# A change to a kernel

A Trainium2 kernel in raw Bass. Each change is traced through the code before it is run; then its result is given, and at the end why.

## The inputs

From the reference program:

~~~python
D_MODEL = 1024
BATCH = 1
SEQ = 256
DEPTH = 1
N_ATTN_HEADS = 8
SUB_HEAD_DIM = 64
V_HEAD_DIM = 2 * SUB_HEAD_DIM
ATTN_WIDTH = N_ATTN_HEADS * V_HEAD_DIM
ROPE_THETA = 10000.0
Q_BLOCK = 128
LAMBDA_BASE = 0.8
LAMBDA_AMP = 0.6
LAMBDA_RATE = 0.3
LRU_WIDTH = 1024
LRU_BLOCKS = 8
LRU_BLOCK_DIM = LRU_WIDTH // LRU_BLOCKS
CONV_WIDTH = 4
CONV_PAD_LEFT = (CONV_WIDTH - 1) // 2
CONV_PAD_RIGHT = CONV_WIDTH - 1 - CONV_PAD_LEFT
LRU_C = 8.0
N_DIRECTIONS = 2
N_GATED_BRANCHES = 2
PROJ_WIDTH = 3 * ATTN_WIDTH + 2 * LRU_WIDTH + N_GATED_BRANCHES * D_MODEL
SPLIT_POINTS = (ATTN_WIDTH, 2 * ATTN_WIDTH, 3 * ATTN_WIDTH,
                3 * ATTN_WIDTH + LRU_WIDTH, 3 * ATTN_WIDTH + 2 * LRU_WIDTH)
N_GROUPS = 4
EXPERTS_PER_GROUP = 4
N_EXPERTS = N_GROUPS * EXPERTS_PER_GROUP
TOP_K_IN_GROUP = 2
EXPERT_HIDDEN = 512
TOKEN_BLOCK = 128
RMS_EPS = 1e-6
DEPTH_2 = 2
HEAD_DIM = 64
N_HEADS = 4
BRANCH_WIDTH = N_HEADS * HEAD_DIM
N_BRANCHES = 4
MLA_Q_RANK = 192
MLA_V_DIM = 64
def setup_inputs(seed=0):
    out = dict(first_inputs(seed))
    for name, value in second_inputs(seed + 1).items():
        if name != "x":
            out[name + "_2"] = value
    return out
def setup_inputs(seed=0):
    import zlib
    import numpy as np
    out = dict(_drawn_inputs(seed))
    spreads = {}
    factors = {'q_norm_gain': 4.316,
     'k_norm_gain': 2.798,
     'lambda_k2': 5.161,
     'lru_ba': 8.0,
     'lru_bi': 5.261,
     'b_group_router': 4.428,
     'b_expert_router': 3.267,
     'mla_q_norm_2': 8.0,
     'mla_kv_norm_2': 8.0,
     'nsa_pos_2': 4.771,
     'nsa_b1_2': 8.0,
     'nsa_b2_2': 8.0,
     'b_merge_2': 8.0}
    for name, (base, spread) in spreads.items():
        noise = np.random.default_rng([zlib.crc32(name.encode()), seed]).standard_normal(out[name].shape)
        drawn = base * np.exp(spread * noise) if base else spread * noise
        out[name] = __import__('jax').numpy.asarray(drawn.astype(out[name].dtype))
    for name, factor in factors.items():
        out[name] = (out[name] * factor).astype(out[name].dtype)
    return out
~~~

## The kernel

This version passes the check below. Parts that the changes do not touch are left out, as marked.

~~~python
import math
from contextlib import ExitStack
import numpy as np
import concourse.bass as bass
from concourse import mybir
P = 128
SEQ = 256
NT = SEQ // P
D = 1024
NC = D // P
PROJ = 7168
HEADS = 8
# ... lines 13 to 32 left out
SLOT = 2048
DENSE, SPARSE, MEDIUM = 3, 12, 4
# ... lines 35 to 60 left out
    def __init__(self, eng, sem, base=0):
        self.eng, self.sem, self.base, self.n = eng, sem, base, 0
    def done(self, instruction):
        instruction.then_inc(self.sem, 1)
        self.n += 1
        return instruction
# ... lines 67 to 69 left out
def two_blocks(nc, w, out, dbg=None):
# ... lines 71 to 73 left out
    with ctx:
        def sb(name, shape, dt=f32):
            return ctx.enter_context(nc.sbuf_tensor(name, shape, dt))
        def sem(name):
            return ctx.enter_context(nc.semaphore(name))
# ... lines 79 to 88 left out
        x_tm = sb("x_tokens", [P, NT, D])
# ... lines 90 to 97 left out
        with ExitStack() as overlay:
# ... lines 99 to 103 left out
            picked = [[over(f"picked_{half}{b}", SLOT)[:, :].rearrange("p (c t) -> p c t", c=NC)
                       for half in ("high", "low")] for b in range(2)]
        with ExitStack() as overlay:
            over("moe_scratch_again", 7 * SLOT, f32)
            pair_rows = over("pair_rows", 2 * SLOT, f32)[:, :].rearrange("p (t z n) -> p t z n", t=NT, z=2)
        pairs = nc.dram_tensor("pairs", (2 * SEQ, D), f32, kind="Internal").ap()
# ... lines 110 to 136 left out
        block_free = [sem(f"block_free{p}") for p in range(2)]
# ... lines 138 to 188 left out
        prep_dve = sem("prepared_dve")
        gates_ready = sem("branch_gates")
        bias_halved = sem("merge_bias_halved")
        l_scores = sem("l_scores")
        l_logs = sem("l_logs")
        l_shift = sem("l_shift")
        l_exp = sem("l_exp")
        l_turned = sem("l_turned")
        l_copied = sem("l_copied")
        l_pv = sem("l_pv")
        l_out = sem("l_out")
        out_ready, stored = sem("out_ready"), sem("stored")
        hid_hi = sem("hidden_high")
        up_rows = sem("first_up_rows")
        hid_rows = sem("first_hidden_rows")
        hid_lo = sem("hidden_low")
        counting = sem("count_constants")
        xn_split = sem("xn_split")
        chosen = sem("experts_chosen")
        counted = sem("places_counted")
        ordered = sem("experts_ordered")
        one_hot = sem("one_hot")
        gathered = sem("gathered")
        picked_hi = sem("picked_high")
        picked_lo = sem("picked_low")
        place_mm = sem("place_products")
        placed = sem("places_ready")
        s_silu = sem("sparse_silu")
        s_hid = sem("sparse_hidden")
        s_turn = sem("sparse_turned")
        s_hi = sem("sparse_hidden_high")
        s_lo = sem("sparse_hidden_low")
        s_out = sem("sparse_out")
        scattered = [sem(f"scattered{b}") for b in range(2)]
        pairs_clear = sem("pairs_clear")
        zeroed = sem("pairs_zeroed")
        rows_in = sem("pair_rows_in")
        tiles, blocks = [], []
        def k_major(m, k0, c0, n=512):
            return m[k0:k0 + 512, c0:c0 + n].rearrange("(k p) n -> p k n", p=P)
        def matrix(m, order, n_last=512):
            for j in order:
                n = n_last if j == order[-1] else 512
                for h in range(2):
                    tiles.append((k_major(m, 512 * h, 512 * j, n), n))
        T_IN = 0
        w_in = w["w_in"][0]
        matrix(w_in, [6, 7, 8, 9, 0, 1, 2, 3, 4, 5, 10, 11, 12, 13])
        T_LRUO = len(tiles)
        matrix(w["w_lru_o"][0], [0, 1])
        T_ATTNO = len(tiles)
        matrix(w["w_attn_o"][0], [0, 1])
        T_OUT = len(tiles)
        OUT_ORDER = [(0, 0), (1, 0), (0, 1), (1, 1)]
        tiles += [(k_major(w["w_out"][0], 512 * h, 512 * j), 512) for j, h in OUT_ORDER]
        T_MOE = len(tiles)
        tiles += [(None, 512)] * (6 * EXPERTS)
        T_LAYERS = len(tiles)
        COLUMN_BLOCKS = [0, 1, 5, 6, 4, 2, 3]
        for j in COLUMN_BLOCKS:
            tiles += [(None, min(512, PROJ2 - 512 * j))] * 2
        tiles += [(None, 512)] * 28
        def raw_slot(i):
            n = i - SMALL_AT[0]
            return n % (RAW_SLOTS + len(MORE_RAW)) if 0 <= n < T_LAYERS - 4 - SMALL_AT[0] else i % RAW_SLOTS
        def earlier_in_slot(i):
            return [n for n in range(i) if raw_slot(n) == raw_slot(i)]
        def raw_tile(i, n=512):
            at = raw_slot(i)
            return raw[:, at, 0:4 * n] if at < RAW_SLOTS else slot(MORE_RAW[at - RAW_SLOTS])[:, 0:4 * n]
        def raw_landed(eng, i, r=0):
            eng.wait_ge(raw_ready[raw_slot(i)], 16 * (len(earlier_in_slot(i)) + 1) + r * (16 // RAW_SLOTS))
# ... lines 261 to 309 left out
        def low(dve, i, r=0, parts=(0, 1)):
            n = tiles[i][1]
            for part in parts:
                cols = slice(2 * n * part, 2 * n * part + 2 * n)
                dve.wait_ge(hi_ready, split_halves(i, r) + part + 1)
                dve.tensor_tensor(lo_tile(i)[:, half_at(part, n)], raw_tile(i, n)[:, cols],
                                  hi_tile(i)[:, half_at(part, n)].bitcast(f32), ALU.subtract).then_inc(lo_ready, 1)
        def block_read(eng, g):
            eng.wait_ge(block_free[g % 2], g // 2 + 1)
# ... lines 319 to 324 left out
        def norm_act(act, k, t):
            nc.scalar.activation(tm(5)[:, t, :], x_tm[:, t, :], ACT.Square, accum_out=n_ss[:, t:t + 1])\
# ... lines 327 to 334 left out
        def norm_dve(dve, k, t):
            scale_dve(dve, k, t)
            dve.tensor_scalar(xn[:, t, :], x_tm[:, t, :], n_rs[:, t:t + 1], None, ALU.mult).then_inc(src_ready, 1)
# ... lines 338 to 399 left out
        def block_start(pe, g, rb=0):
            if g >= 2:
                pe.wait_ge(block_free[g % 2], g // 2 + rb)
# ... lines 403 to 463 left out
        def rows_out(j, t):
            return bank(2 * j + t), x_tm[:, t, 512 * j:512 * j + 512]
# ... lines 466 to 517 left out
        def free_both(dve, count):
            dve.wait_ge(x_rows, count)
            for p in range(2):
                dve.nop().then_inc(block_free[p], 1)
# ... lines 522 to 620 left out
        def first_act(act):
# ... lines 622 to 634 left out
            def read_block(g):
                act.wait_ge(tile_used, halves_of(2 * g + 2))
                src = pair(g)
                if g < 2:
                    nc.scalar.activation(slot(0)[:, g * 1024:(g + 1) * 1024], src, ACT.Copy)\
                        .then_inc(block_free[g % 2], 1)
                elif g < 4:
                    nc.scalar.activation(slot(1)[:, (g - 2) * 1024:(g - 1) * 1024], src, ACT.Gelu_apprx_tanh)\
                        .then_inc(block_free[g % 2], 1)
                elif g < 10:
# ... lines 645 to 648 left out
                    nc.scalar.activation(dst[:, :, n:n + 512], src.rearrange("p (t n) -> p t n", t=NT), ACT.Copy)\
                        .then_inc(block_free[g % 2], 1)
                else:
# ... lines 652 to 658 left out
                    last.then_inc(block_free[g % 2], 1)
# ... lines 660 to 771 left out
        def first_dve(dve):
# ... lines 773 to 777 left out
            def lows(n):
                for _ in range(n):
                    low(dve, half[0] // 2, parts=(half[0] % 2,))
# ... lines 781 to 1000 left out
        def gate_product(dve, g):
# ... lines 1002 to 1004 left out
            if g < 16:
                block_read(dve, 12 + g % 2)
                dve.scalar_tensor_tensor(m, slot(9)[:, n:n + 1024], 1.0, pair(g), ALU.add, ALU.mult)\
                    .then_inc(block_free[g % 2], 1)
            else:
                t = slot(7)[:, n:n + 1024]
                dve.scalar_tensor_tensor(t, slot(8)[:, n:n + 1024], 1.0, pair(g), ALU.add, ALU.mult)\
                    .then_inc(block_free[g % 2], 1)
                block_read(dve, g)
                dve.tensor_tensor(m, m, t, ALU.add).then_inc(merged_ready, 1)
        M0, B0 = T_MOE, T_MOE // 2
# ... lines 1016 to 1025 left out
            if len(dims) == 1:
                return a
            names = "abcd"[:len(dims)]
            return a.rearrange(f"p ({' '.join(names)}) -> p {' '.join(names)}", **dict(zip(names, dims)))
        g_dif, g_exp = scratch(2, 4), scratch(2, 4)
        e_dif, e_exp = scratch(2), scratch(2)
        w_top = [scratch(2), scratch(2)]
        cs = slot(1)[:, 0:NT * EXPERTS]
        cs_rank = slot(1)[:, 32:32 + NT * EXPERTS].rearrange("p (t r) -> p t r", t=NT)
        place_rank = slot(1)[:, 64:64 + NT * EXPERTS].rearrange("p (t r) -> p t r", t=NT)
        second_rank = slot(1)[:, 96:96 + NT * EXPERTS].rearrange("p (t r) -> p t r", t=NT)
        along, across = slot(1)[:, 128:256], slot(1)[:, 256:257]
        tie_row, row_of = slot(1)[:, 257:273], slot(1)[:, 273:275]
        half_row = slot(1)[:, 275:276]
        silu_n, hid_n, hidT_n = (slot(1)[:, a:a + 256] for a in (512, 768, 1024))
        picked_plain = [fm(7), fm(8)]
        below, ones = mid_hi[:, 6, 0:P], mid_hi[:, 6, P:2 * P]
        sel_r = mid_lo[:, 6, 0:NT * EXPERTS].rearrange("p (t e) -> p t e", t=NT)
        rows_r = mid_lo[:, 6, 32:32 + 2 * NT * EXPERTS].rearrange("p (t r z) -> p t r z", t=NT, z=2)
        one_hots = [m[:, 4:6, :] for m in (mid_hi, mid_lo)]
        y_stage = [tm(11)[:, b, :] for b in range(2)]
        def gate_at(i):
            return M0 + 6 if i == 0 else M0 + 4 + 6 * i if i < MEDIUM else SMALL_AT[i - MEDIUM]
        def up_at(i):
            return gate_at(i) + 2
        def down_at(i):
            if i < MEDIUM:
                return M0 + 14 + 6 * i if i < MEDIUM - 1 else M0 + 30
            j = i - MEDIUM
            return SMALL_AT[j] + 6 - j % 2
        def group_of(i):
            return i // 2 if i < MEDIUM else 2 + (i - MEDIUM) // 4
        def slots_of(i):
# ... lines 1059 to 1071 stand in the diff
            for k in (0, 2):
                half_ready(pe, i, k)
            for s in range(4):
                for k in range(4):
                    for q, (a, b) in enumerate(passes(act_hi, act_lo, i)):
                        last = pe.matmul(pair(g)[:, s * SEQ:(s + 1) * SEQ], b[:, k * 512 + s * P:k * 512 + (s + 1) * P],
                                         a[:, 4 + k, :], start=False, stop=(k == 3 and q == 2), skip_group_check=True)
                if s == 1:
                    last.then_inc(up_rows, 1)
            last.then_inc(tile_used, 2)
        def down_tile(pe, i, g, c0=0, halves=False, k0=0, k1=4):
            if k0 == 0:
                block_start(pe, g)
            for k in range(k0, k1):
                if halves and k % 2 == 0:
                    pe.wait_ge(hid_lo, k // 2 + 1)
                half_ready(pe, i, k)
                for t in range(NT):
                    for q, (a, b) in enumerate(passes(mid_hi, mid_lo, i)):
                        last = pe.matmul(pair(g)[:, t * 512:(t + 1) * 512], a[:, c0 + k, t * P:(t + 1) * P],
                                         b[:, k * 512:(k + 1) * 512], start=(k == 0 and q == 0),
                                         stop=(k == 3 and q == 2))
                half_used(last, k)
        def item_tile(pe, i, out, k0, a_hi, a_lo, cols, first, final):
            for k in range(4):
                half_ready(pe, i, k)
                for q, (a, b) in enumerate(passes(a_hi, a_lo, i)):
                    last = pe.matmul(out, a[:, k0 + k, cols], b[:, k * 512:(k + 1) * 512],
                                     start=(first and k == 0 and q == 0), stop=(final and k == 3 and q == 2))
                half_used(last, k)
        def small_tile(pe, i, out, stationary, first, final):
            raw_landed(pe, i)
            for k in range(4):
# ... lines 1105 to 1142 left out
        def gather_chunk(pe, q, c):
# ... lines 1144 to 1159 left out
            if c == 3:
                for i in members(q):
                    n = slots_of(i).stop - slots_of(i).start
                    for at in range(0, P, n):
                        for t in range(NT):
                            last = pe.matmul(bank(7)[at:at + n, 64 + 2 * i:66 + 2 * i],
                                             one_hots[q % 2][:, t, slots_of(i)].bitcast(f32),
                                             rows_r[:, t, DENSE + i, :].bitcast(f32), start=(t == 0), stop=(t == 1),
# ... lines 1168 to 1226 left out
        def item_down(pe, i):
            pe.wait_ge(s_lo, i + 1)
            for n in range(2):
                if i:
                    pe.wait_ge(s_out, 2 * i - 1 + n)
                else:
                    pe.wait_ge(block_free[1], DB_DOWN[0] // 2 + 1)
                item_tile(pe, down_at(i) + n, bank(2 + n), 0, mid_hi, mid_lo, slice(0, P), True, True)
        def moe_pe(pe):
            def dense_tile(d, part, h, k0=0, k1=4):
                if part == "d":
                    if h == 0 and k0 == 0:
                        pe.wait_ge(hid_lo, d + 2)
                    return down_tile(pe, D_DOWN[d][h], DB_DOWN[d] + h, hidden_at(d), k0=k0, k1=k1)
                if (d, part, h, k0) == (1, "u", 0, 0):
                    pe.wait_ge(s_out, 2 * MEDIUM)
                i, g = (D_GATE[d][h], DB_GATE[d]) if part == "g" else (D_UP[d][h], DB_UP[d])
                feature_tile(pe, i, g, h, act_hi, act_lo, k0=k0, k1=k1)
            for t in range(NT):
                turn_late_pe(pe, 2, xn, t)
            first_routed_tile(pe, M0, B0, 2)
            second_routed_tile(pe, M0 + 1, B0)
            count_places(pe)
            feature_tile(pe, M0 + 2, B0 + 1, 0, act_hi, act_lo)
            up_tile_by_rows(pe, M0 + 3, B0 + 1)
            down_tile(pe, D_DOWN[0][0], DB_DOWN[0], halves=True)
            for c in range(2):
                gather_chunk(pe, 0, c)
            down_tile(pe, D_DOWN[0][1], DB_DOWN[0] + 1)
            for c in range(2, 4):
                gather_chunk(pe, 0, c)
            for i in range(MEDIUM):
# ... lines 1259 to 1262 left out
                if i == 0:
                    pe.wait_ge(block_free[0], DB_DOWN[0] // 2 + 1)
                else:
                    pe.wait_ge(s_silu, i)
                item_tile(pe, gate_at(i), bank(0), 0, *picked[q % 2], cols, True, False)
                if after:
                    gather_chunk(pe, after, 0)
                if i:
                    turn_hidden(pe, i - 1)
                if i % 2 == 0:
                    pe.wait_ge(picked_lo, 4 * q + 4)
                item_tile(pe, gate_at(i) + 1, bank(0), 4, *picked[q % 2], cols, False, True)
                if after:
                    gather_chunk(pe, after, 1)
                if i:
                    pe.wait_ge(s_hid, i)
                item_tile(pe, up_at(i), bank(1), 0, *picked[q % 2], cols, True, False)
                if after:
                    gather_chunk(pe, after, 2)
                item_tile(pe, up_at(i) + 1, bank(1), 4, *picked[q % 2], cols, False, True)
                if after:
                    gather_chunk(pe, after, 3)
                if i:
                    item_down(pe, i - 1)
            pe.wait_ge(s_silu, MEDIUM)
            pe.wait_ge(s_hid, MEDIUM)
            dense_tile(1, "g", 0)
            turn_hidden(pe, MEDIUM - 1)
            dense_tile(1, "g", 1)
            item_down(pe, MEDIUM - 1)
            for i in range(MEDIUM, SPARSE):
                beside, *more = AMID_TILES[i - MEDIUM]
                small_gate_up(pe, i)
                dense_tile(*beside, 0, 2)
                turn_small(pe, i)
                dense_tile(*beside, 2, 4)
                for tile in more:
# ... lines 1300 to 1306 stand in the diff
                    last = token_rows(pe, D_DOWN[DENSE][n], DB_DOWN[DENSE] + n, 0, t, mid_hi, mid_lo, halves=1,
                                      c0=hidden_at(DENSE))
                if t == 0:
                    last.then_inc(out_rows, 1)
        def dense_silu(act, d):
            g = DB_GATE[d]
            act.wait_ge(tile_used, halves_of(D_GATE[d][1] + 1))
            if d == 1:
                act.wait_ge(s_hid, MEDIUM)
            elif d:
                act.wait_ge(hid_lo, d + 1)
            nc.scalar.activation(silu_g, pair(g), ACT.Silu).then_inc(block_free[g % 2], 1)
        def dense_high(act, d):
            g = DB_UP[d]
            act.wait_ge(block_free[g % 2], g // 2 + 1)
            c0 = hidden_at(d)
            nc.scalar.activation(mid_hi[:, c0:c0 + 4, :], hid.rearrange("p (k t) -> p k t", k=4), ACT.Copy)\
                .then_inc(hid_hi, 1)
        def first_hidden_high(act, half):
            if half:
                act.wait_ge(block_free[DB_UP[0] % 2], DB_UP[0] // 2 + 1)
            else:
                act.wait_ge(hid_rows, 1)
            rows = slice(2 * half, 2 * half + 2)
            nc.scalar.activation(mid_hi[:, rows, :], hid.rearrange("p (k t) -> p k t", k=4)[:, rows, :], ACT.Copy)\
                .then_inc(hid_hi, 1)
        def pick_high(act, n):
            q, c = n // 4, n % 4
            to = picked[q][0] if q < 2 else picked_plain[q - 2]
            act.wait_ge(gathered, n + 1)
            for f in range(2):
                last = nc.scalar.activation(to[:, 2 * c + f, :], bank(5 + n % 2)[:, f * SEQ:(f + 1) * SEQ],
                                            ACT.Copy, scale=G2(2 * c + f))
# ... lines 1340 to 1369 left out
        def moe_act(act):
            roots_ready(act)
            for t in range(NT):
                act.wait_ge(x_rows, 1 + t)
                norm_act(act, 1, t)
                if t == 0:
                    high(act, M0)
            high(act, M0 + 1)
# ... lines 1378 to 1380 left out
            high(act, M0 + 2)
            act.wait_ge(src_ready, 6)
            nc.scalar.activation(xn_hi, xn, ACT.Copy).then_inc(xn_split, 1)
            for n in range(6):
# ... lines 1385 to 1387 left out
                high(act, M0 + n + 3)
# ... lines 1389 to 1401 left out
                    pick_high(act, 3)
            for i in range(MEDIUM):
                after = (1, None, 2, 3)[i]
                for n in range(6 if i else 4):
                    high(act, gate_at(i) + n + 3)
                    if after and n < 4:
                        pick_high(act, 4 * after + n)
                    if n == 1 and i:
                        item_high(act, i - 1)
                    if n == 2:
                        item_silu(act, i)
                    if n >= 4:
                        item_out(act, i - 1, n - 4)
            high(act, M0 + 31)
            item_high(act, MEDIUM - 1)
            dense_silu(act, 1)
            for n in range(2):
                item_out(act, MEDIUM - 1, n)
            for i in range(MEDIUM, SPARSE):
                beside, *more = AMID_TILES[i - MEDIUM]
                high(act, DENSE_AT[beside])
                small_silu(act, i)
                for tile in more:
                    high(act, DENSE_AT[tile])
                if i == SPARSE - 1:
                    high(act, M0 + 92)
                small_turned(act, i)
                for d, part, h in (beside, *more):
                    if (part, h) == ("g", 1):
                        dense_silu(act, d)
                    if (part, h) == ("u", 1):
                        dense_high(act, d)
# ... lines 1434 to 1440 stand in the diff
            dve.wait_ge(block_free[g_gate % 2], g_gate // 2 + 1)
            if d == 1:
                dve.wait_ge(s_turn, MEDIUM)
            dve.tensor_tensor(hid, pair(g), silu_g, ALU.mult).then_inc(block_free[g % 2], 1)
            dve.wait_ge(hid_hi, d + 2)
            c0 = hidden_at(d)
            dve.tensor_tensor(mid_lo[:, c0:c0 + 4, :], hid.rearrange("p (k t) -> p k t", k=4),
                              mid_hi[:, c0:c0 + 4, :].bitcast(f32), ALU.subtract).then_inc(hid_lo, 1)
        def first_hidden(dve, half):
            g, cols = DB_UP[0], slice(512 * half, 512 * half + 512)
            if half:
                dve.wait_ge(tile_used, halves_of(D_UP[0][1] + 1))
            else:
                dve.wait_ge(up_rows, 1)
                dve.wait_ge(block_free[DB_GATE[0] % 2], DB_GATE[0] // 2 + 1)
            dve.tensor_tensor(hid[:, cols], pair(g)[:, cols], silu_g[:, cols], ALU.mult)\
                .then_inc(*((block_free[g % 2], 1) if half else (hid_rows, 1)))
        def first_hidden_low(dve, half):
            dve.wait_ge(hid_hi, half + 1)
            rows = slice(2 * half, 2 * half + 2)
            dve.tensor_tensor(mid_lo[:, rows, :], hid.rearrange("p (k t) -> p k t", k=4)[:, rows, :],
                              mid_hi[:, rows, :].bitcast(f32), ALU.subtract).then_inc(hid_lo, 1)
        def dense_add(dve, d, n, before):
            g = DB_DOWN[d] + n
            dve.wait_ge(tile_used, halves_of(D_DOWN[d][n] + 1))
            dve.wait_ge(block_free[before % 2], before // 2 + 1)
            for t in range(NT):
                xs = x_tm[:, t, 512 * n:512 * n + 512]
                c = cs[:, t * EXPERTS:t * EXPERTS + 1] if d == 0 else cs_rank[:, t, d - 1:d]
                last = dve.scalar_tensor_tensor(xs, pair(g)[:, t * 512:(t + 1) * 512], c, xs, ALU.mult, ALU.add)
            last.then_inc(block_free[g % 2], 1)
        def first_match(dve, own, values, best, out4):
# ... lines 1473 to 1521 left out
        def weigh(dve, own, g_one, one1, one2):
# ... lines 1523 to 1527 left out
            w1, w2 = w_top
# ... lines 1529 to 1544 left out
        def order_experts(dve, own):
            E = EXPERTS
# ... lines 1547 to 1549 left out
            wide = scratch(2, E, E)
# ... lines 1551 to 1569 left out
            return place, is_rank, wide
        def by_rank(dve, own, is_rank, wide, out, values):
            E = EXPERTS
            own.done(dve.tensor_tensor(wide, is_rank.unsqueeze(1).broadcast_to([P, NT, E, E]),
                                       values.unsqueeze(2).broadcast_to([P, NT, E, E]), ALU.mult))
            own.wait()
            own.done(dve.tensor_reduce(out, wide, AX.X, ALU.add))
            own.wait()
        def pair_rows_of(dve, own, is_rank, wide, second):
            by_rank(dve, own, is_rank, wide, second_rank, second.rearrange("p t g e -> p t (g e)"))
# ... lines 1580 to 1582 left out
        def pick_tokens(dve, q):
            if q >= 2:
                dve.wait_ge(place_mm, q - 1)
            for t in range(NT):
                for i in members(q):
                    cols = slots_of(i)
                    last = dve.tensor_scalar(one_hots[q % 2][:, t, cols], along[:, 0:cols.stop - cols.start],
                                             place_rank[:, t, DENSE + i:DENSE + i + 1], None, ALU.is_equal)
# ... lines 1591 to 1593 left out
            dve.wait_ge(picked_hi, n + 1)
            for f in range(2):
                k = 2 * c + f
                last = dve.scalar_tensor_tensor(picked[q % 2][1][:, k, :], bank(5 + n % 2)[:, f * SEQ:(f + 1) * SEQ],
                                                G2(k), picked[q % 2][0][:, k, :].bitcast(f32), ALU.mult, ALU.subtract)
            last.then_inc(picked_lo, 1)
        def pair_places(dve, own, q):
            these = members(q)
            k = len(these)
            sums, at = scratch(2 * k), scratch(k)
            dve.wait_ge(place_mm, q + 1)
            own.done(dve.tensor_copy(sums, bank(7)[:, 64 + 2 * these[0]:64 + 2 * these[0] + 2 * k]))
            own.wait()
            two = sums.rearrange("p (j z) -> p j z", z=2)
            own.done(dve.scalar_tensor_tensor(at, two[:, :, 1], -4.0 * SEQ, two[:, :, 0], ALU.mult, ALU.add))
            own.wait()
            to = place_i[:, these[0]:these[0] + k]
            if q < 2:
                dve.tensor_scalar(to, at, 4.0 * SEQ, None, ALU.add).then_inc(placed, 1)
            else:
                dve.tensor_scalar(to, at, 2.0, half_row, ALU.mult, ALU.add).then_inc(placed, 1)
        def small_hidden(dve, i):
            dve.wait_ge(tile_used, halves_of(up_at(i) + 2))
            dve.wait_ge(s_silu, i + 1)
            dve.wait_ge(s_turn, i)
            dve.tensor_tensor(hid_n, SMALL_UP, silu_n, ALU.mult).then_inc(s_hid, 1)
        def item_hidden(dve, i):
            dve.wait_ge(tile_used, halves_of(up_at(i) + 2))
            dve.wait_ge(s_silu, i + 1)
            if i:
                dve.wait_ge(s_turn, i)
            dve.tensor_tensor(hid_s, bank(1), silu_s, ALU.mult).then_inc(s_hid, 1)
        def item_low(dve, i):
# ... lines 1627 to 1638 stand in the diff
            low(dve, M0 + 1)
            dve.wait_ge(router_split, 1)
            dve.tensor_tensor(router_w[:, :, 1, :], prm("router_w").rearrange("p (k n) -> p k n", k=NC),
                              router_w[:, :, 0, :].bitcast(f32), ALU.subtract).then_inc(router_split, 1)
            turn_dve(dve, 2, act_hi, act_lo, G2)
            dve.wait_ge(counting, 2)
            own.done(dve.tensor_scalar(below, along, across, None, ALU.is_lt))
            own.done(dve.tensor_scalar(ones, along, 0.0, None, ALU.is_ge))
            own.done(dve.tensor_scalar(half_row, across, 63.5, 8.0 * SEQ, ALU.is_gt, ALU.add))
            low(dve, M0 + 2)
            dve.wait_ge(xn_split, 1)
            dve.tensor_tensor(xn_lo, xn, xn_hi.bitcast(f32), ALU.subtract).then_inc(xn_split, 1)
            at = [M0 + 3]
            def between(n):
                for _ in range(n):
                    low(dve, at[0])
                    at[0] += 1
            between(1)
            g_one, one1, one2, second = choose(dve, own)
            place, is_rank, wide = order_experts(dve, own)
            between(1)
            by_rank(dve, own, is_rank, wide, place_rank, place)
            between(1)
            assert at[0] == M0 + 6, at
            first_hidden(dve, 0)
            pick_tokens(dve, 0)
            first_hidden_low(dve, 0)
            first_hidden(dve, 1)
            first_hidden_low(dve, 1)
            pair_rows_of(dve, own, is_rank, wide, second)
            low(dve, M0 + 6)
            weigh(dve, own, g_one, one1, one2)
            pick_tokens(dve, 1)
            by_rank(dve, own, is_rank, wide, cs_rank, cs.rearrange("p (t e) -> p t e", t=NT))
            low(dve, M0 + 7)
            pick_low(dve, 0)
            pick_low(dve, 1)
            dense_add(dve, 0, 0, B0 - 2)
            low(dve, M0 + 8)
            pick_low(dve, 2)
            pick_low(dve, 3)
            dense_add(dve, 0, 1, B0 - 1)
            pair_places(dve, own, 0)
            for i in range(MEDIUM):
                after = (1, None, 2, 3)[i]
                for n in range(6 if i else 4):
                    low(dve, gate_at(i) + n + 3)
                    if after and n < 4:
                        if after < 2:
                            pick_low(dve, 4 * after + n)
                    if n == 1 and i:
                        item_low(dve, i - 1)
                    if n == 2 and i in (1, 2):
                        pick_tokens(dve, i + 1)
                    if n == 3:
                        item_hidden(dve, i)
                        if after:
                            pair_places(dve, own, after)
            low(dve, M0 + 31)
            item_low(dve, MEDIUM - 1)
            for i in range(MEDIUM, SPARSE):
                beside, *more = AMID_TILES[i - MEDIUM]
                low(dve, DENSE_AT[beside])
                small_hidden(dve, i)
                for tile in more:
                    low(dve, DENSE_AT[tile])
                if i == SPARSE - 1:
                    low(dve, M0 + 92)
                for d, part, h in (beside, *more):
                    if (part, h) == ("u", 1):
# ... lines 1709 to 1721 stand in the diff
                    dve.wait_ge(out_rows, 2)
                for n in range(2):
                    o, xs = rows_out(n, t)
                    last = dve.scalar_tensor_tensor(xs, o, cs_rank[:, t, DENSE - 1:DENSE], xs, ALU.mult, ALU.add)
                last.then_inc(x_rows, 1)
                if t == 0:
                    norm_dve(dve, 2, 0)
                    low(dve, TB)
            free_both(dve, 4)
        def expert_source(m, e, k0, c0):
            return m[bass.ds(e, 1)][:, k0:k0 + 512, c0:c0 + 512].rearrange("o (k p) n -> p (o k) n", p=P)
        def moe_sp(sp):
            wg, wu, wd = (w[n][0] for n in ("w_expert_gate", "w_expert_up", "w_expert_down"))
            def gate_up(m, at, e):
                for h in range(2):
                    load_tile(sp, at + h, 0, (expert_source(m, e, 512 * h, 0), 512))
            def down(at, e):
                for h in range(2):
                    load_tile(sp, at + h, 0, (expert_source(wd, e, 0, 512 * h), 512))
            def dense_load(tile, e):
                d, part, h = tile
                source = expert_source(wd, e, 0, 512 * h) if part == "d" else \
                    expert_source(wg if part == "g" else wu, e, 512 * h, 0)
                load_tile(sp, DENSE_AT[tile], 0, (source, 512))
            gate_up(wg, D_GATE[0][0], 0)
            gate_up(wu, D_UP[0][0], 0)
            down(D_DOWN[0][0], 0)
            sp.wait_ge(ordered, 1)
            def expert(r):
                return sp.value_load(order_i[0:1, r:r + 1], min_val=0, max_val=EXPERTS - 1)
            before = None
            for i in range(MEDIUM):
                e = expert(DENSE + i)
                gate_up(wg, gate_at(i), e)
                gate_up(wu, up_at(i), e)
# ... lines 1757 to 1765 stand in the diff
                gate_up(wg, gate_at(i), e)
# ... lines 1767 to 1778 stand in the diff
            for n in range(4):
                pool.dma_start(pairs[n * P:(n + 1) * P, :], slot(6)[:, 0:1024]).then_inc(zeroed, 16)
        def moe_pool(pool):
            pool.wait_ge(merged_ready, 2)
            pool.iota(along, [[1, P]], base=0, channel_multiplier=0, allow_small_or_imprecise_dtypes=True)
            pool.iota(across, [[0, 1]], base=0, channel_multiplier=1, allow_small_or_imprecise_dtypes=True)
            pool.iota(row_of, [[2 * P, NT]], base=0, channel_multiplier=2, allow_small_or_imprecise_dtypes=True)
            pool.iota(tie_row, [[-1, EXPERTS]], base=EXPERTS - 1, channel_multiplier=0,
                      allow_small_or_imprecise_dtypes=True).then_inc(counting, 1)
            pool.wait_ge(counting, 1)
            pool.memset(tie_row[:, 0:1], -2.0 * EXPERTS * SEQ).then_inc(counting, 1)
            pool.wait_ge(zeroed, 64)
            for i in range(SPARSE):
                pool.wait_ge(s_out, 2 * i + 2)
                pool.wait_ge(placed, group_of(i) + 1)
                if i < MEDIUM:
                    to, rows, n = pairs[:, :], y_stage[i % 2], 2 * SEQ
                else:
                    to, rows, n = pairs[:, :].rearrange("r (h n) -> (r h) n", h=2), y_stage[i % 2][:, 0:512], 4 * SEQ
                pool.indirect_dma_start(to, bass.IndirectOffsetOnAxis(ap=place_i[:, i:i + 1], axis=0), rows, None,
# ... lines 1799 to 1805 stand in the diff
        GATES_FIRST = W_CMP - W_GATE
        B_GATE, B_BRANCH, B_LOUT = 8, 16, 24
        TB, BB = T_LAYERS, T_MOE // 2 + 16
        def gate_tile(n):
            return W_GATE + n if n < GATES_FIRST else W_CMP + 2 + n - GATES_FIRST
        def branch_tile(half, br):
            return W_BRANCH + 2 * half + br // 2
        KINDS = ["A", "D", "B", "cmp", "slc", "win"]
        GROUPS_L = [(kind, t) for kind in KINDS for t in range(NT)]
        NG = len(GROUPS_L)
        PREPARED = [t == 0 and kind not in ("slc", "win") for kind, t in GROUPS_L]
        ROUNDS = [t + 1 if kind != "cmp" else 1 for kind, t in GROUPS_L]
        FIRST_ROUND = [sum(ROUNDS[:g]) for g in range(NG + 1)]
        NR = FIRST_ROUND[NG]
        G = [gate_tile(n) for n in range(16)]
        AHEAD = [[(5, 0, 4)], [(6, 2, 4)], [(13, 0, 4)], [(G[0], 2, 4)], [(G[5], 0, 4)], [(G[6], 2, 4)],
                 [(G[10], 0, 3)], [(G[11], 0, 2)], [(G[12], 0, 2)], [(G[13], 0, 2)], [(G[14], 0, 2)], [(G[15], 0, 2)]]
        BETWEEN = [[(6, 0, 2)], [(7, 0, 2), (7, 2, 4)], [(G[0], 0, 2)], [(G[1], 0, 2), (G[1], 2, 4)],
                   [(G[6], 0, 2)], [(G[7], 0, 2), (G[7], 2, 4)], [(G[10], 3, 4)], [(G[11], 2, 4)],
                   [(G[12], 2, 4)], [(G[13], 2, 3), (G[13], 3, 4)], [(G[14], 2, 4)], [(G[15], 2, 3), (G[15], 3, 4)]]
        D_SCORES = 7
        proj = arena[:, 0:NT * PROJ2].rearrange("p (t n) -> p t n", t=NT)
        kTs = arena[:, 7168:8192].rearrange("p (h t) -> p h t", h=4)
        gates = slot(4, 4)
        y_tm = tm(8)
        mask_at = 9 * SLOT
        mask_all = arena[:, mask_at:mask_at + 5 * 512]
        mask = {m: arena[:, mask_at + 512 * n:mask_at + 512 * n + 512].rearrange("p (t k) -> p t k", t=NT)
                for n, m in enumerate(MASKS)}
        pTs = arena[:, mask_at + 2560:mask_at + 3072]
        qTs = arena[:, mask_at + 3072:mask_at + 4096].rearrange("p (h t) -> p h t", h=4)
        uq = slot(7)[:, 0:768].rearrange("p (k n) -> p k n", k=2)
        ukv = slot(7)[:, 768:1280]
# ... lines 1839 to 1867 left out
        def layer_pe(pe, l):
# ... lines 1869 to 1876 left out
            def evicted(g):
                pe.wait_ge(block_free[(BB + g) % 2], (BB + g) // 2 + 1 + rb)
# ... lines 1879 to 2048 left out
        def layer_act(act, l):
# ... lines 2050 to 2054 left out
            def evict(g):
# ... lines 2056 to 2059 left out
                nc.scalar.activation(proj[:, :, 512 * j:512 * j + n], src, ACT.Copy)\
                    .then_inc(block_free[(BB + g) % 2], 1)
            def evicted(g):
                act.wait_ge(block_free[(BB + g) % 2], (BB + g) // 2 + 1 + rb)
# ... lines 2064 to 2066 left out
            def feed_gate(n):
                feed(gate_tile(n))
                if n % 2:
# ... lines 2070 to 2075 left out
                    last.then_inc(block_free[g % 2], 1)
# ... lines 2077 to 2259 left out
        def layer_dve(dve, l):
# ... lines 2261 to 2263 left out
            def feed(n, parts=(0, 1)):
                low(dve, TB + n + 2, r, parts)
            turn_rows_dve(dve, k, act_hi, act_lo, NGAIN, 0)
            low(dve, TB + 1, r)
# ... lines 2268 to 2363 left out
            def arguments(g, kind, t):
# ... lines 2365 to 2370 left out
                if kind == "D":
# ... lines 2372 to 2382 left out
                    if t:
                        dve.nop().then_inc(block_free[(BB + D_SCORES) % 2], 1)
# ... lines 2385 to 2510 left out
            for half in range(2):
                g = BB + B_BRANCH - 2 + half
                dve.wait_ge(block_free[g % 2], g // 2 + 1 + rb)
# ... lines 2514 to 2518 left out
            def add_parts(half):
                g = BB + B_BRANCH + 4 * half + 3
                m = merged_part(half, 0)
                dve.wait_ge(block_free[g % 2], g // 2 + 1 + rb)
# ... lines 2523 to 2526 left out
            for half in range(2):
                for br in range(4):
# ... lines 2529 to 2531 left out
                    dve.scalar_tensor_tensor(merged_part(half, br), gate, 1.0, pair(g), ALU.add, ALU.mult)\
                        .then_inc(block_free[g % 2], 1)
# ... lines 2534 to 2546 left out
            if l + 1 < LAYERS:
                norm_dve(dve, l + 3, 0)
                low(dve, TB, r + L_TILES)
# ... lines 2550 to 2561 left out
        def layer_pool(pool, l):
            rb = l * (L_BLOCKS // 2)
            for half in range(2):
                for br in (1, 2):
                    g = BB + B_BRANCH + 4 * half + br
                    pool.wait_ge(block_free[g % 2], g // 2 + 1 + rb)
# ... lines 2568 to 2601 left out
        def last_dve(dve, t):
            dve.wait_ge(gain_in, 16)
            scale_dve(dve, LAYERS + 2, t)
            dve.scalar_tensor_tensor(xn[:, t, :], x_tm[:, t, :], n_rs[:, t:t + 1], gain_row, ALU.mult, ALU.mult)\
# ... lines 2606 to 2612 left out
        def _(sp):
            for t in range(NT):
                sp.dma_start(x_tm[:, t, :], w["x"][0][t * P:(t + 1) * P, :]).then_inc(x_in[t], 16)
# ... lines 2616 to 2622 left out
        def _(pool):
# ... lines 2624 to 2629 left out
            for l in range(LAYERS):
                for g in (BB - 2, BB - 1):
                    pool.wait_ge(block_free[g % 2], g // 2 + 1 + l * (L_BLOCKS // 2))
# ... lines 2633 to 2637 left out
                if l + 1 < LAYERS:
                    for g in (BB + B_BRANCH - 2, BB + B_BRANCH - 1):
                        pool.wait_ge(block_free[g % 2], g // 2 + 1 + l * (L_BLOCKS // 2))
# ... lines 2641 to 2751 left out
~~~

## The check

Each version is built for the chip and then run in the instruction-level simulator with its race detector on. The run must end, and the outputs must be finite and agree with the reference within bounds. A version can fail by a data race, a semaphore race, a deadlock, NaN or inf, wrong values, a read of memory that it has not written, or a refusal by the build. The simulator fills memory that was never written with NaN and refuses most reads of bytes that still belong to an earlier tile. The race detector takes semaphore waits and drains, with what follows from them, as order. Queue order serves between TensorE's matmuls and transposes, except in the row-tile case below; on another engine it does not order a compute instruction's write after an earlier compute instruction's read, whatever the distance. It also counts as data races, when nothing orders them, two engines on one PSUM bank and 32-partition quadrant, reads included; two matmuls from different row tiles of one tiling mode into one bank and quadrant; and two Pool instructions in which different Q7 cores both read or both write the same 16 partitions, the cores being counted from each operand's start partition. A wait on an engine's compute instruction covers its earlier compute instructions. Most reads of SBUF or PSUM bytes last written under another tensor's name are refused, padding included.

## Change 1, to the kernel above

~~~diff
--- before.py
+++ after.py
@@ -1059,13 +1059,15 @@
             return slice(i % 2 * P, i % 2 * P + P) if i < MEDIUM else slice(i % 4 * 64, i % 4 * 64 + 64)
         def members(q):
             return range(2 * q, 2 * q + 2) if q < 2 else range(4 * q - 4, 4 * q)
-        DENSE_TILES = [(d, part, h) for d in range(1, DENSE + 1) for part in "gud" for h in range(2)]
+        DENSE_TILES = [(d, part, h) for d, part in ((1, "g"), (1, "u"), (1, "d"), (2, "g"), (2, "u"), (3, "g"), (3, "u"),
+                                                    (2, "d"), (3, "d")) for h in range(2)]
         DENSE_AT = dict(zip(DENSE_TILES, [M0 + 28, M0 + 29, *AMID, *range(M0 + 92, M0 + 96)]))
         AMID_TILES = [[DENSE_TILES[2 + AMID.index(n)] for n in range(a + 4, a + 6 - j % 2)] for j, a in enumerate(SMALL_AT)]
         D_GATE, D_UP, D_DOWN = ([[M0 + 2 * z, M0 + 2 * z + 1]] + [[DENSE_AT[d, part, h] for h in range(2)]
                                                                   for d in range(1, DENSE + 1)]
                                 for z, part in enumerate("gud"))
-        DB_GATE, DB_UP, DB_DOWN = ([B0 + 4 * d + z for d in range(DENSE + 1)] for z in range(3))
+        DB_GATE, DB_UP = [B0, B0 + 4, B0 + 8, B0 + 10], [B0 + 1, B0 + 5, B0 + 9, B0 + 11]
+        DB_DOWN = [B0 + 2, B0 + 6, B0 + 12, B0 + 14]
         def hidden_at(d):
             return 4 if d == DENSE else 0
         def up_tile_by_rows(pe, i, g):
@@ -1300,7 +1302,7 @@
                     dense_tile(*tile)
                 small_down(pe, i)
             for h in range(2):
-                dense_tile(DENSE, "u", h)
+                dense_tile(DENSE - 1, "d", h)
             pe.wait_ge(hid_lo, DENSE + 2)
             for t in range(NT):
                 for n in range(2):
@@ -1434,7 +1436,6 @@
                 small_out(act, i)
             for n in range(93, 96):
                 high(act, M0 + n)
-            dense_high(act, DENSE)
         def dense_hidden(dve, d):
             g, g_gate = DB_UP[d], DB_GATE[d]
             dve.wait_ge(tile_used, halves_of(D_UP[d][1] + 1))
@@ -1627,12 +1628,11 @@
             dve.wait_ge(s_hi, i + 1)
             dve.tensor_tensor(mid_lo[:, 0:4, 0:P], bank(4).rearrange("p (k t) -> p k t", k=4),
                               mid_hi[:, 0:4, 0:P].bitcast(f32), ALU.subtract).then_inc(s_lo, 1)
-        def add_pairs(dve, own):
-            dve.wait_ge(rows_in, 16)
+        def add_pairs(dve, own, t):
+            dve.wait_ge(rows_in, 16 * t + 16)
             for z in range(2):
-                for t in range(NT):
-                    own.done(dve.scalar_tensor_tensor(x_tm[:, t, :], pair_rows[:, t, z, :], w_top[z][:, t:t + 1],
-                                                      x_tm[:, t, :], ALU.mult, ALU.add))
+                own.done(dve.scalar_tensor_tensor(x_tm[:, t, :], pair_rows[:, t, z, :], w_top[z][:, t:t + 1],
+                                                  x_tm[:, t, :], ALU.mult, ALU.add))
                 own.wait()
         def moe_dve(dve, own):
             norm_dve(dve, 1, 1)
@@ -1709,13 +1709,14 @@
                         dense_hidden(dve, d)
                     if part == "d":
                         dense_add(dve, d, h, DB_DOWN[d] if h else DB_DOWN[d - 1] + 1)
-            for n in range(93, 96):
-                low(dve, M0 + n)
-            dense_hidden(dve, DENSE)
-            dve.wait_ge(block_free[(DB_DOWN[DENSE - 1] + 1) % 2], (DB_DOWN[DENSE - 1] + 1) // 2 + 1)
-            add_pairs(dve, own)
+            low(dve, M0 + 93)
+            low(dve, M0 + 94)
+            for h in range(2):
+                dense_add(dve, 2, h, DB_DOWN[2] if h else DB_DOWN[1] + 1)
+            low(dve, M0 + 95)
             dve.wait_ge(block_free[(DB_DOWN[DENSE - 1] + 1) % 2], (DB_DOWN[DENSE - 1] + 1) // 2 + 1)
             for t in range(NT):
+                add_pairs(dve, own, t)
                 if t:
                     dve.wait_ge(tile_used, halves_of(D_DOWN[DENSE][1] + 1))
                 else:
@@ -1757,9 +1758,9 @@
                 if i:
                     down(down_at(i - 1), before)
                 before = e
-            wide = expert(0)
+            wides = {1: expert(0)}
             for h in range(2):
-                dense_load((1, "g", h), wide)
+                dense_load((1, "g", h), wides[1])
             down(down_at(MEDIUM - 1), before)
             for i in range(MEDIUM, SPARSE):
                 e = expert(DENSE + i)
@@ -1767,12 +1768,13 @@
                 gate_up(wu, up_at(i), e)
                 for tile in AMID_TILES[i - MEDIUM]:
                     if tile[1:] == ("g", 0):
-                        wide = expert(tile[0] - 1)
-                    dense_load(tile, wide)
+                        wides[tile[0]] = expert(tile[0] - 1)
+                    dense_load(tile, wides[tile[0]])
                 down(down_at(i), e)
-            for part in "ud":
+            for d in (2, 3):
+                e = expert(d - 1)
                 for h in range(2):
-                    dense_load((DENSE, part, h), wide)
+                    dense_load((d, "d", h), e)
         def clear_pairs(pool):
             pool.memset(slot(6)[:, 0:1024], 0.0).then_inc(pairs_clear, 1)
             pool.wait_ge(pairs_clear, 1)
@@ -1799,7 +1801,9 @@
                                         bounds_check=n - 1, oob_is_err=False).then_inc(scattered[i % 2], 16)
             for b in range(2):
                 pool.wait_ge(scattered[b], 16 * (SPARSE // 2))
-            pool.dma_start(pair_rows, pairs[:, :].rearrange("(t p z) n -> p t z n", p=P, z=2)).then_inc(rows_in, 16)
+            for t in range(NT):
+                pool.dma_start(pair_rows[:, t, :, :], pairs[t * SEQ:(t + 1) * SEQ, :].rearrange("(p z) n -> p z n", z=2))\
+                    .then_inc(rows_in, 16)
         L_TILES, L_BLOCKS = 40, 26
         W_GATE, W_CMP, W_BRANCH, W_OUT = 14, 23, 32, 36
         EARLY_A = 4
~~~

### Trace

1. The hunks, in order.
- Dense order: `DENSE_TILES` puts both `(3, "g")` and `(3, "u")` before `(2, "d")`. `DB_GATE`, `DB_UP` and `DB_DOWN` become explicit lists. This touches the weight tile indices and the PSUM pair numbers.
- PE tail: `dense_tile(DENSE - 1, "d", h)` replaces the two up tiles of expert 3.
- ACT tail: the final `dense_high(act, DENSE)` goes.
- `add_pairs` takes `t` and waits for `16 * t + 16` on `rows_in`.
- DVE tail: `dense_hidden(DENSE)` goes, two `dense_add` calls come in, and `add_pairs` moves into the token loop.
- SP: a `wides` dictionary, and the last four loads become the down tiles of 2 and 3.
- Pool: one `pair_rows` DMA becomes two, both counting on `rows_in`.

2. Tile numbering. Each of the 9 pairs appears twice, so there are 18 tiles. Two go to M0+28 and M0+29, twelve to `AMID`, four to M0+92..95. `AMID_TILES` takes 2 tiles for even j and 1 for odd j, so 12 over eight items:
- j=0: (1,u,0),(1,u,1). j=1: (1,d,0). j=2: (1,d,1),(2,g,0). j=3: (2,g,1).
- j=4: (2,u,0),(2,u,1). j=5: (3,g,0). j=6: (3,g,1),(3,u,0). j=7: (3,u,1).
- M0+92..95 hold (2,d,0),(2,d,1),(3,d,0),(3,d,1).

3. Do the SP loads match? `wides[1]` is set first. `wides[2]` is set at j=2 and `wides[3]` at j=5, each before its "u" tiles. The tail loads d=2 with `expert(1)` and d=3 with `expert(2)`, two tiles each, which is M0+92..95 in order. The right weights arrive.

4. PSUM blocks. Even numbers run B0, +2, +4, +6, +8 (gate 2), +10 (gate 3), +12 (down 2), +14 (down 3). Odd ones run +1, +3, +5, +7, +9 (up 2), +11 (up 3), +13, +15. Is each freed once, in that order? Even frees after +6 come from `dense_silu(2)`, `dense_silu(3)`, `dense_add(2,0)` and the end. Odd frees come from `dense_hidden(2)`, `dense_hidden(3)`, `dense_add(2,1)` and the end. `block_start` for +12 waits for `g // 2`, met by `dense_silu(3)`; for +13 it is met by the product in `dense_hidden(3)`. There are still sixteen numbers, so later bases are unchanged.

5. Does a cycle appear at j=6 or j=7? At j=6, ACT runs `dense_silu(3)`, which waits for `hid_lo` at 4. The count is 2 from expert 0, 3 after d=1 and 4 after d=2, and `dense_hidden(2)` ran on DVE at j=4. At j=7 (i=11), PE runs `small_gate_up`, half of (3,u,1), `turn_small`, the other half, then `small_down`. ACT calls `small_turned(11)` before `dense_high(3)`, so what the small item needs is not held behind the dense wait. DVE calls `small_hidden(11)` and `low(M0+92)` before `dense_hidden(3)`. That one waits for PE's second half, whose predecessors do not depend on it. ACT waits for the product, DVE then waits `hid_hi` at 5, and ACT supplies it. The bodies of the small helpers are left out, but no cycle shows in the printed order.

6. Hidden buffers. `hidden_at(2)` is rows 0..3 and `hidden_at(3)` is rows 4..7, so d=3 can be split while d=2 is unread. `silu_g` is rewritten only after `hid_lo` 4. `hid` is rewritten only after `hid_hi` 4, which DVE waited for in `dense_hidden(2)`. Rows 4..6 of `mid_hi` and `mid_lo` held `one_hots` and the rows tables, read by the gathers of the medium phase. The up tile of d=3 comes later on PE, and its `tile_used` wait covers those reads.

7. DVE tail. `low` 93 and 94 run, then `dense_add(2,0)` waits for tile M0+92 through `halves_of(M0+93)`, and `dense_add(2,1)` for M0+93. Is `low(M0+95)` needed earlier? PE needs tile 95 only in `token_rows`, after both down tiles of 2, so placing it after the adds blocks nothing. PE's `hid_lo` wait at `DENSE + 2` = 5 is met by `dense_hidden(3)` in the loop. For `x_tm`, `before` is B0+7 for h=0 and B0+12 for h=1, covering the earlier adds. B0+13 is then awaited before `add_pairs`.

8. Per-token `add_pairs`. For t=0 it updates `x_tm[:, 0, :]` with z=0, waits, z=1, waits, then the bank product is added and `norm_dve(dve, 2, 0)` runs. For t=1 the other row is touched. The two tokens are disjoint, and `own.wait()` separates dependent updates.

9. DMA contents. `pairs[t * SEQ:(t + 1) * SEQ, :]` is 256 rows, viewed as 128 p by 2 z by 1024. That gives row 256t + 2p + z, which is what `(t p z)` gave and what `row_of` uses. The destination `pair_rows[:, t, :, :]` keeps partitions in dim 0. Bytes and name are right.

10. The counting. Pool issues, with nothing between, two `pool.dma_start(...)` calls, each `.then_inc(rows_in, 16)`. DVE at t=0 does `dve.wait_ge(rows_in, 16)`. Is 16 reached only by the first DMA? The Trainium skill's DMA page says a Pool DMA's 16 is sixteen separate +1 writes from engines that finish independently, and that with two DMAs in flight on one semaphore a wait meant for the first can pass on the second's early completions. For example, 12 from t=0 plus 4 from t=1 make 16 while four engines' shares of `pair_rows[:, 0]` have not landed. Both run on the Pool queue; can that close it? The same page says DMAs through the same engine are not ordered, and nothing orders them across the 16 engines.

11. Does any other line close it? Pool waits neither for `rows_in` nor for DVE between the trips of `for t in range(NT)`. Before the first issue it has waited on both `scattered` semaphores, so both DMAs are ready at once. The t=1 wait for 32 needs everything and is sound. The t=0 wait for 16 is not. Elsewhere shared counts are awaited in full (`zeroed`, 64), and `x_in[t]` has a semaphore per token. DVE's read of `pair_rows[:, 0, z, :]` has only this wait to protect it.

12. Weighing. Reordering, bank counts, loads and addresses hold on the printed lines. The fault is that `rows_in` at 16 can be met by increments of either DMA, a semaphore race present on every schedule, because the two DMAs are unordered by construction. A data race on `pair_rows` is its consequence, so it ranks second. Some chance of a pass remains if the detector takes DMAs of one queue as completing in order. The version is expected to fail with a semaphore race.

Verdict before the run: it fails with a semaphore race (chance of passing: 17 in 100).

### Result

The version failed with a semaphore race.

~~~text
SemaphoreRace: DVE (I-9913) waits for semaphore $208 pair_rows_in >= 16, which can be met by Pool (I-910) (incremented it to 16) and also by Pool (I-911) (incremented it to 32): on hardware the wait may pass after either.
~~~

## Trying a fix

Step 10 found it: I-910 and I-911 are the two `pair_rows` DMAs on `rows_in` ($208), and I-9913 is the DVE wait for 16. The second increment needs order after the first. A Pool wait before the second DMA supplies it without another semaphore.

~~~diff
--- before.py
+++ after.py
@@ -1803,4 +1803,6 @@
                 pool.wait_ge(scattered[b], 16 * (SPARSE // 2))
             for t in range(NT):
+                if t:
+                    pool.wait_ge(rows_in, 16 * t)
                 pool.dma_start(pair_rows[:, t, :, :], pairs[t * SEQ:(t + 1) * SEQ, :].rearrange("(p z) n -> p z n", z=2))\
                     .then_inc(rows_in, 16)
~~~

The second DMA is issued only after all 16 increments of the first, so `rows_in` at 16 means that token 0 has landed, and 32 means both. Pool waits on its own finished DMA, so no cycle arises, and no semaphore is added. What remains is a second fault: token 1 of `pair_rows` is now read after `x_rows` announces token 0, and left-out layer code may reuse those bytes. That risk looks moderate. Chance of passing: 77 in 100.

The patched version passed the check.

The run confirms that the wait for 16 can now be met by the first DMA alone; the patched version was not run on a chip. The patch cures the fault but adds more order than needed: the second load can no longer be in flight beside the first. One semaphore per token, with each DMA and each DVE wait using its own token's at 16, would need no such order. The forecast's second fault was a guess at left-out lines; none showed.

## Why change 1 failed

The deciding rule comes from the Trainium skill's DMA page: a Pool DMA's 16 is a count of separate +1 writes from engines that finish independently, and nothing orders DMAs across them. The kernel before had one load and one wait for 16, so only one DMA could meet it. A chip could be harmed: the page reports stale data on trn2 from this sharing; this kernel was not run on one.

The trace in hindsight. The forecast was right, for the right cause. Step 10 and the ordering argument of step 11 decided it, and both hold; the example of 12 plus 4 is arithmetically sound. Step 11's remark that shared counts elsewhere are awaited in full is too broad: `raw_landed` waits for `16 * (len(earlier_in_slot(i)) + 1)` on a semaphore that later loads into the same slot also raise. A wait below the final total is sound where those later increments are ordered after it or after the increments it counts. The recount agrees on 18 dense tiles, 12 of them in `AMID`, sixteen block numbers, `hid_lo` at 4 and 5, and row 256t + 2p + z. Steps 2 and 5 leaned on left-out lines (`AMID`, `SMALL_AT`, the small helpers). The patched version keeps the whole reordering and passes, which settles those doubts for the simulator. It also shows no data race on `pair_rows`, the consequence that step 12 ranked second.

To carry over. When one DMA is split into several on the same semaphore, check every wait below the full total. It is sound only if each increment that it does not count is ordered after the wait, or after the increments that it counts; otherwise wait for the full total or give each DMA its own semaphore.
